# A change to a kernel

A Trainium2 kernel in Tile for eight cores. Each change is traced through the code before it is run; then its result is given, and at the end why.

## The inputs

From the reference program:

~~~python
D_MODEL = 1024
BATCH = 1
SEQ = 1024
DEPTH = 1
N_MIXERS = 2
N_HGRN = (DEPTH + N_MIXERS - 1) // N_MIXERS
N_CONV = DEPTH // N_MIXERS
HGRN_EXPAND = 128
HGRN_HEADS = D_MODEL // HGRN_EXPAND
HGRN_DK = HGRN_EXPAND
HGRN_FDIM = HGRN_HEADS * HGRN_DK
HGRN_DV = D_MODEL // HGRN_HEADS
HGRN_CHUNK = 64
CONV_WIDTH = 31
FFN_CONV_WIDTH = 3
D_FF = 2816
N_MOD = 6
EPS = 1e-6
kernel_name = "hybrid_hgrn2_conformer_convffn_adaln"
_drawn_inputs = setup_float32
def setup_float32(seed: int = 0) -> dict:
    key = jax.random.key(0)
    ks = jax.random.split(key, 24)
    D, F = D_MODEL, D_FF
    nrm = lambda k, shape, s: jax.random.normal(k, shape, jnp.float32) * s
    return {
        "x": nrm(ks[0], (BATCH, SEQ, D), 1.0),
        "c": nrm(ks[1], (BATCH, D), 1.0),
        "ada_w": nrm(ks[2], (DEPTH, D, N_MOD * D), 0.5 * D ** -0.5),
        "ada_b": nrm(ks[3], (DEPTH, N_MOD * D), 0.02),
        "pre_mix_g": 1.0 + nrm(ks[4], (DEPTH, D), 0.02),
        "post_mix_g": 1.0 + nrm(ks[5], (DEPTH, D), 0.02),
        "pre_ffn_g": 1.0 + nrm(ks[6], (DEPTH, D), 0.02),
        "post_ffn_g": 1.0 + nrm(ks[7], (DEPTH, D), 0.02),
        "hgrn_w_in": nrm(ks[8], (N_HGRN, D, 2 * HGRN_FDIM + 2 * D), D ** -0.5),
        "hgrn_lb_logits": nrm(ks[9], (DEPTH + 1, HGRN_FDIM), 1.0),
        "hgrn_gnorm_g": 1.0 + nrm(ks[10], (N_HGRN, HGRN_DV), 0.02),
        "hgrn_w_out": nrm(ks[11], (N_HGRN, D, D), D ** -0.5),
        "conv_w_in": nrm(ks[12], (N_CONV, D, 2 * D), D ** -0.5),
        "conv_b_in": nrm(ks[13], (N_CONV, 2 * D), 0.02),
        "conv_dw_w": nrm(ks[14], (N_CONV, CONV_WIDTH, D), CONV_WIDTH ** -0.5),
        "conv_dw_b": nrm(ks[15], (N_CONV, D), 0.02),
        "conv_ln_g": 1.0 + nrm(ks[16], (N_CONV, D), 0.02),
        "conv_ln_b": nrm(ks[17], (N_CONV, D), 0.02),
        "conv_w_out": nrm(ks[18], (N_CONV, D, D), D ** -0.5),
        "conv_b_out": nrm(ks[19], (N_CONV, D), 0.02),
        "ffn_w_up": nrm(ks[20], (DEPTH, D, 2 * F), D ** -0.5),
        "ffn_dw_w": nrm(ks[21], (DEPTH, FFN_CONV_WIDTH, 2 * F), FFN_CONV_WIDTH ** -0.5),
        "ffn_dw_b": nrm(ks[22], (DEPTH, 2 * F), 0.02),
        "ffn_w_down": nrm(ks[23], (DEPTH, F, D), F ** -0.5),
    }
def setup_float32(seed=0):
    import zlib
    import numpy as np
    out = dict(_drawn_inputs(seed))
    spreads = {}
    factors = {'pre_mix_g': 7.453,
     'post_mix_g': 8.0,
     'pre_ffn_g': 20.739,
     'post_ffn_g': 34.09,
     'hgrn_gnorm_g': 8.0,
     'ffn_dw_b': 21.505}
    for name, (base, spread) in spreads.items():
        noise = np.random.default_rng([zlib.crc32(name.encode()), seed]).standard_normal(out[name].shape)
        drawn = base * np.exp(spread * noise) if base else spread * noise
        out[name] = __import__('jax').numpy.asarray(drawn.astype(out[name].dtype))
    for name, factor in factors.items():
        out[name] = (out[name] * factor).astype(out[name].dtype)
    return out
def setup_inputs():
    return {k: jnp.asarray(v).astype(jnp.bfloat16) for k, v in setup_float32(0).items()}
~~~

## The kernel

This version passes the check below.

~~~python
from concourse import mybir
import concourse.bass as bass
dt = mybir.dt
BF, F32 = dt.bfloat16, dt.float32
ACT = mybir.ActivationFunctionType
ALU = mybir.AluOpType
EPS = 1e-6
GROUP = [list(range(8))]
def input_shard_spec():
    return {}
def bc(ap, axis, n):
    ap = ap.unsqueeze(axis)
    shape = list(ap.shape)
    shape[axis] = n
    return ap.to_broadcast(shape)
def kernel(tc, ins, outs):
    nc = tc.nc
    v, s, g, t, sp = nc.vector, nc.scalar, nc.gpsimd, nc.tensor, nc.sync
    x = ins["x"][0]
    ada = ins["ada_w"][0]
    w_in = ins["hgrn_w_in"][0]
    wu_d = ins["ffn_w_up"][0]
    wd_d = ins["ffn_w_down"][0]
    out = outs[0][0]
    act = s.activation
    pid = sp.partition_id()
    pid_v = v.partition_id()
    P = tc.sbuf_pool(name="P", bufs=1)
    p = P.__enter__()
    PS = tc.psum_pool(name="PS", bufs=1)
    ps = PS.__enter__()
    M = tc.sbuf_pool(name="M", bufs=1)
    m = M.__enter__()
    def pst(shape, dty, name, tag):
        return ps.tile(shape, dty, name=name, tag=tag, bufs={"pj": 3, "kv": 2}.get(tag, 1))
    def dep(inst, prev, cls):
        tc.add_manual_dep(inst.ins, prev.ins.name, mybir.DependencyInfo(cls, mybir.DependencyReason.DATA), reason="order")
        return inst
    def after(inst, prev):
        return dep(inst, prev, mybir.DependencyClass.NoSync)
    dma_chain = []
    def wload(dst, src, gate=None, depth=2):
        d = sp.dma_start(out=dst, in_=src)
        if gate is not None:
            dep(d, gate, mybir.DependencyClass.Sync)
        elif len(dma_chain) >= depth:
            dep(d, dma_chain[-depth], mybir.DependencyClass.Sync)
        dma_chain.append(d)
    NLE = "natural_log_exp_and_others"
    tab0 = s.preload_act_table_set(NLE)
    xr = m.tile([128, 1024], BF, name="xr")
    xh = m.tile([32, 1024], BF, name="xh")
    xn = m.tile([128, 1024], BF, name="xn")
    xnT = [m.tile([128, 4, 128], BF, name=f"xnT{i}") for i in range(2)]
    for h in range(2):
        sp.dma_start(out=xr[h * 64 : (h + 1) * 64, :], in_=x[bass.ds(pid * 64 + h * 512, 64), :])
    crow = p.tile([1, 128], BF, name="crow")
    sp.dma_start(out=crow[:], in_=ins["c"][0][bass.ds(pid * 128, 128)].unsqueeze(0))
    adaA = m.tile([128, 2048], BF, name="adaA")
    sp.dma_start(out=adaA[:], in_=ada[bass.ds(pid * 128, 128), 0:2048])
    adaB = m.tile([128, 4096], BF, name="adaB")
    w4 = [m.tile([128, 8, 128], BF, name=f"w4_{n}") for n in range(4)]
    def w4src(n):
        return w_in[:, bass.ds(pid * 128 + n * 1024, 128)].rearrange("(k p) c -> p k c", p=128)
    rowA = p.tile([112, 128], BF, name="rowA")
    rowB = p.tile([88, 128], BF, name="rowB")
    rowC = p.tile([59, 128], BF, name="rowC")
    dww = ins["ffn_dw_w"][0]
    def rows(dst, lo, src, eng):
        n = src.shape[0] // 128
        eng.dma_start(out=dst[lo : lo + n, :], in_=src.rearrange("(k p) -> k p", p=128))
    sp.dma_start(out=rowC[57:59, :], in_=ins["hgrn_lb_logits"][:, bass.ds(pid * 128, 128)])
    sp.dma_start(out=w4[1][:], in_=w4src(1))
    sp.dma_start(out=w4[0][:], in_=w4src(0))
    ident = p.tile([128, 128], BF, name="ident")
    v.memset(ident[:], 1.0)
    g.affine_select(out=ident[:], in_=ident[:], pattern=[[-1, 128]], compare_op=ALU.is_equal, fill=0.0, base=0, channel_multiplier=1)
    rows(rowC, 0, ins["ada_b"][0], g)
    rows(rowC, 48, ins["pre_mix_g"][0], g)
    rows(rowC, 56, ins["hgrn_gnorm_g"][0], g)
    g.dma_start(out=xh[:], in_=x.rearrange("(b t) d -> b t d", t=64)[:, 62:64, :])
    rows(rowA, 0, ins["post_mix_g"][0], g)
    rows(rowA, 8, ins["pre_ffn_g"][0], g)
    rows(rowA, 16, ins["post_ffn_g"][0], g)
    rows(rowA, 24, ins["ffn_dw_b"][0], g)
    rows(rowA, 68, dww[2], g)
    rows(rowB, 0, dww[0], g)
    rows(rowB, 44, dww[1], g)
    hT = [m.tile([128, 8, 4, 2, 64], BF, name=f"hT{i}") for i in range(2)]
    def tl(name, dty=BF, shape=(128, 512)):
        return m.tile(list(shape), dty, name=name, bufs=2)
    th = [tl("th", F32) for _ in range(2)]
    lf = [tl("lf", F32) for _ in range(2)]
    epst = p.tile([128, 1], F32, name="epst")
    v.memset(epst[:], EPS)
    one1 = p.tile([1, 1], BF, name="one1")
    v.memset(one1[:], 1.0)
    ones = p.tile([128, 128], BF, name="ones")
    v.memset(ones[:], 1.0)
    hmask = p.tile([128, 16], BF, name="hmask")
    v.memset(hmask[:], 1.0)
    v.memset(hmask[:, 0:2], 0.0)
    MS = tc.manual_schedule(engines={mybir.EngineType.PE})
    MS.__enter__()
    cps = pst([128, 1], F32, "cps", "tp")
    t.matmul(cps[:], crow[:], one1[:], start=True, stop=True)
    cT = p.tile([128, 2], F32, name="cT")
    v.tensor_copy(cT[:, 0:1], cps[:])
    v.tensor_scalar(cT[:, 1:2], cps[:], -80.0, None, ALU.max)
    ce = p.tile([128, 1], F32, name="ce")
    after(act(ce[:], cT[:, 1:2], ACT.Exp, scale=-1.0), tab0)
    v.tensor_scalar(ce[:], ce[:], 1.0, None, ALU.add)
    v.reciprocal(ce[:], ce[:])
    cond = p.tile([128, 1], BF, name="cond")
    v.tensor_mul(cond[:], cT[:, 0:1], ce[:])
    def matvec(adat, nj, name, tag="tp", prev=None):
        mp = pst([128, nj], F32, name + "ps", tag)
        for j in range(nj):
            a = t.matmul(mp[:, j : j + 1], adat[:, j * 128 : (j + 1) * 128], cond[:], start=True, stop=True)
            if prev is not None and j == 0:
                after(a, prev)
        mine = p.tile([128, nj], F32, name=name)
        v.tensor_copy(mine[:], mp[:])
        return mine, p.tile([128, 8, nj], F32, name=name + "e")
    m1, m1e = matvec(adaA, 16, "mod1")
    ssx = m.tile([128, 3], F32, name="ssx")
    jx = xn
    after(act(jx[:, 0:512], xr[:, 0:512], ACT.Square, accum_out=ssx[:, 0:1]), tab0)
    v.scalar_tensor_tensor(jx[:, 512:1024], xr[:, 512:1024], 1.0, xr[:, 512:1024], ALU.mult, ALU.mult, accum_out=ssx[:, 1:2])
    v.tensor_add(ssx[:, 2:3], ssx[:, 0:1], ssx[:, 1:2])
    act(ssx[:, 2:3], ssx[:, 2:3], ACT.Ln, bias=epst[:], scale=1.0 / 1024)
    act(ssx[:, 2:3], ssx[:, 2:3], ACT.Exp, scale=-0.5)
    v.tensor_scalar(xn[:], xr[:], ssx[:, 2:3], None, ALU.mult)
    xnp = pst([128, 8, 128], BF, "xnp", "pj")
    for k in range(8):
        lastT = t.transpose(xnp[:, k, :], xn[:, k * 128 : (k + 1) * 128], ident[:])
    v.tensor_copy(xnT[0][:], xnp[:, 0:4, :])
    s.copy(xnT[1][:], xnp[:, 4:8, :])
    def modsum(every, nj, off, name):
        mod = p.tile([128, nj], F32, name=name + "s")
        v.tensor_reduce(mod[:], every[:].rearrange("p r j -> p j r"), mybir.AxisListType.X, ALU.add)
        v.tensor_add(mod[:], mod[:], pC[:, off : off + nj])
        return mod
    def bcast(cc, dst, srct, sem):
        return cc.remote_dma_broadcast_einops(dst, srct, remote_sem=sem, repeat="R p f -> S p R f")
    hTf = [hT[i][:].rearrange("p r k h t -> p r (k h t)") for i in range(2)]
    with tc.collective(replica_groups=GROUP, shared_outs=[m1e[:], hT[0][:], hT[1][:]], sems=3, stream="ag") as cc:
        n0 = bcast(cc, m1e[:], m1[:], cc.sems[0])
        n1 = bcast(cc, hTf[0], xnT[0][:].rearrange("p k t -> p (k t)"), cc.sems[1])
        n2 = bcast(cc, hTf[1], xnT[1][:].rearrange("p k t -> p (k t)"), cc.sems[2])
        cc.wait_inc(cc.sems[0], n0, acquire=[m1e[:]])
        cc.wait_inc(cc.sems[1], n1, acquire=[hT[0][:]])
        cc.wait_inc(cc.sems[2], n2, acquire=[hT[1][:]])
    pC = p.tile([128, 59], F32, name="pC")
    tpc = pst([128, 59], BF, "tpc", "tp")
    t.transpose(tpc[:], rowC[:], ident[0:59, 0:59])
    v.tensor_copy(pC[:], tpc[:])
    xT = [p.tile([128, 8, 66], BF, name=f"xT{h}") for h in range(2)]
    xp = pst([128, 8, 128], BF, "xp", "op")
    for k in range(8):
        (t.transpose(xp[:, k, :], xr[:, k * 128 : (k + 1) * 128], ident[:]))
    for h in range(2):
        s.copy(xT[h][:, :, 2:66], xp[:, :, h * 64 : (h + 1) * 64])
    def warmup(n):
        warm = pst([128, 512], F32, "warm", "op")
        for i in range(n):
            t.matmul(warm[:], ones[:], xr[:, 0:512], start=True, stop=True)
    warmup(4)
    mod1 = modsum(m1e, 16, 0, "mod1")
    G1 = p.tile([128, 8], F32, name="G1")
    v.scalar_tensor_tensor(G1[:], mod1[:, 8:16], 1.0, pC[:, 48:56], ALU.add, ALU.mult)
    sh1 = p.tile([128, 8], BF, name="sh1")
    v.tensor_copy(sh1[:], mod1[:, 0:8])
    pbias = [p.tile([128, 1], F32, name=f"pbias{n}") for n in range(4)]
    def prep(n):
        br = pst([128, 1], F32, "br", "tp" if n % 2 else "ao")
        for k in range(8):
            t.matmul(br[:], w4[n][:, k, :], sh1[:, k : k + 1], start=(k == 0), stop=(k == 7))
        if n == 1:
            v.tensor_scalar(pbias[n][:], br[:], 0.5, None, ALU.mult)
        else:
            v.tensor_copy(pbias[n][:], br[:])
        if n >= 3:
            return g.tensor_mul(w4[n][:], w4[n][:], bc(G1[:], 2, 128))
        for k in range(8):
            last = v.tensor_scalar(w4[n][:, k, :], w4[n][:, k, :], G1[:, k : k + 1], None, ALU.mult)
        return last
    gate = prep(1)
    gate0 = prep(0)
    wload(w4[2][:], w4src(2), gate=gate)
    wload(w4[3][:], w4src(3))
    wload(adaB[:], ada[bass.ds(pid * 128, 128), 2048:6144])
    wo = p.tile([128, 8, 1024], BF, name="wo", tag="wo")
    for k in range(0, 8, 2):
        wload(wo[:, k : k + 2, :], ins["hgrn_w_out"][0, k * 128 : (k + 2) * 128, :].rearrange("(k p) c -> p k c", p=128))
    wu0 = p.tile([128, 8, 2, 1408], BF, name="wu0")
    CG = [(0, 256), (256, 512), (512, 768), (768, 1024), (1024, 1408)]
    def load_wu(w, base):
        for lo, hi in CG:
            for ab in range(2):
                c0_ = ab * 2816 + base
                wload(w[:, :, ab, lo:hi], wu_d[:, c0_ + lo : c0_ + hi].rearrange("(k p) c -> p k c", p=128))
    wu0_pieces = [(ab, lo, hi) for lo, hi in CG for ab in range(2)]
    def wu0_load(n0, n1, gate=None):
        for i, (ab, lo, hi) in enumerate(wu0_pieces[n0:n1]):
            wload(
                wu0[:, :, ab, lo:hi],
                wu_d[:, ab * 2816 + lo : ab * 2816 + hi].rearrange("(k p) c -> p k c", p=128),
                gate=gate if i == 0 else None,
            )
    wu0_load(0, 5)
    amask = m.tile([128, 128], BF, name="amask")
    smask = m.tile([128, 512], BF, name="smask")
    atm = [m.tile([128, 4, 128], BF, name=f"atm{h}") for h in range(2)]
    kis = [[m.tile([128, 8, 64], BF, name=f"ki{h}_{i}") for i in range(1, 4)] for h in range(2)]
    send = [m.tile([128, 8, 66], BF, name=f"send{h}") for h in range(2)]
    identf = p.tile([128, 128], F32, name="identf")
    g.memset(amask[:], 1.0)
    g.affine_select(out=amask[:], in_=amask[:], pattern=[[1, 128]], compare_op=ALU.is_ge, fill=0.0, base=0, channel_multiplier=-1)
    g.affine_select(out=amask[:, 64:128], in_=amask[:, 64:128], pattern=[[0, 64]], compare_op=ALU.is_ge, fill=0.0, base=-64, channel_multiplier=1)
    g.memset(smask[:], 1.0)
    g.memset(smask[:].rearrange("p (c l) -> p c l", l=64)[:, :, 0:1], 0.0)
    for h in range(2):
        g.memset(atm[h][:], 0.0)
        for i in range(2):
            g.memset(kis[h][i][:], 0.0)
    g.memset(send[0][:, 0, 0:2], 0.0)
    g.tensor_copy(identf[:], ident[:])
    lb = p.tile([128, 4], F32, name="lb")
    after(v.tensor_sub(lb[:, 0:1], pC[:, 58:59], pC[:, 57:58]), gate)
    v.tensor_scalar(lb[:, 0:1], lb[:, 0:1], 80.0, None, ALU.min)
    lastexp = act(lb[:, 0:1], lb[:, 0:1], ACT.Exp)
    v.tensor_scalar(lb[:, 0:1], lb[:, 0:1], 1.0, None, ALU.add)
    v.reciprocal(lb[:, 0:1], lb[:, 0:1])
    v.tensor_scalar(lb[:, 0:1], lb[:, 0:1], 4.54e-5, None, ALU.max)
    v.tensor_scalar(lb[:, 1:2], lb[:, 0:1], -0.5, 0.5, ALU.mult, ALU.add)
    v.tensor_scalar(lb[:, 2:3], lb[:, 0:1], 0.5, 0.5, ALU.mult, ALU.add)
    v.tensor_scalar(lb[:, 3:4], lb[:, 1:2], -1.0, None, ALU.mult)
    c1, c0, c1n = lb[:, 1:2], lb[:, 2:3], lb[:, 3:4]
    gn = p.tile([128, 1], F32, name="gn")
    v.tensor_copy(gn[:], pC[:, 56:57])
    vt = m.tile([128, 8, 128], BF, name="vt")
    S32 = []
    S16 = [m.tile([128, 4, 128], BF, name=f"S16_{i}", bufs=1) for i in range(4)]
    def proj_k(pp, n, h, k0):
        for k in range(k0, k0 + 4):
            t.matmul(pp[:], w4[n][:, k, :], hT[k // 4][:, :, k % 4, h, :], start=(k == 0), stop=(k == 7))
    def proj(n, h):
        pp = pst([128, 512], F32, "pj", "pj")
        proj_k(pp, n, h, 0)
        proj_k(pp, n, h, 4)
        return pp
    def vproj(h):
        pv = proj(2, h)
        vT = tl("qe")
        s.copy(vT[:], pv[:])
        return vT
    def vtrans(h, vT):
        vp = pst([128, 4, 128], BF, "vp", "tp")
        for b in range(4):
            t.transpose(vp[:, b, :], vT[:, b * 128 : (b + 1) * 128], ident[:])
        v.tensor_copy(vt[:, 4 * h : 4 * h + 4, :], vp[:])
    pf = [pst([128, 512], F32, "pj", "pj") for h in range(2)]
    warmup(3)
    for h in range(2):
        proj_k(pf[h], 1, h, 0)
    xhp = pst([128, 8, 32], BF, "xhp", "op")
    for k in range(8):
        (t.transpose(xhp[:, k, :], xh[:, k * 128 : (k + 1) * 128], ident[0:32, 0:32]))
    xhs = p.tile([128, 8, 34], BF, name="xhs")
    v.memset(xhs[:, :, 0:2], 0.0)
    (v.tensor_copy(xhs[:, :, 2:34], xhp[:]))
    for h in range(2):
        (v.tensor_copy(xT[h][:, :, 0:2], xhs[:, :, bass.ds(pid_v * 2 + 16 * h, 2)]))
    hm = p.tile([128, 2], BF, name="hm")
    v.tensor_copy(hm[:], hmask[:, bass.ds(pid_v * 2, 2)])
    pA = p.tile([128, 112], F32, name="pA")
    pB = p.tile([128, 88], F32, name="pB")
    for src, dst, n in ((rowA, pA, 112), (rowB, pB, 88)):
        tp = pst([128, 112], BF, "rps", "kv")
        (t.transpose(tp[:, 0:n], src[:], ident[0:n, 0:n]))
        (v.tensor_copy(dst[:], tp[:, 0:n]))
    warmup(1)
    for h in range(2):
        proj_k(pf[h], 1, h, 4)
    T = {}
    offs = {1: 0, 2: 2, 3: 5}
    oR = [p.tile([128, 8, 66], BF, name=f"oR{h}") for h in range(2)]
    S32 = []
    def tanh(key, src):
        T[key] = tl("th" if key[0] == "f" else "thq", F32)
        return act(T[key][:], src[:], ACT.Tanh, scale=0.5, bias=pbias[1][:])
    def lnf(h):
        T["lf", h] = tl("lf", F32)
        act(T["lf", h][:], T["f", h][:], ACT.Ln, scale=c1, bias=c0)
    def kk(h):
        T["kk", h] = tl("kk")
        v.tensor_scalar(T["kk", h][:], T["f", h][:], c1n, c1, ALU.mult, ALU.add)
    def scan(h):
        T["b", h] = tl("bcum", F32)
        v.tensor_tensor_scan(T["b", h][:], smask[:], T["lf", h][:], 0.0, ALU.mult, ALU.add)
    def esub(h):
        b16 = T["b", h][:].rearrange("p (c l) -> p c l", l=16)
        T["e", h] = tl("lf", F32)
        v.tensor_sub(T["e", h][:].rearrange("p (c l) -> p c l", l=16), b16, bc(b16[:, :, 7], 2, 16))
    def xfac(h):
        b4 = T["b", h][:].rearrange("p (c j l) -> p c j l", j=4, l=16)
        r = b4[:, :, :, 7]
        X = tl("X", F32, (128, 8, 18))
        for i in (1, 2, 3):
            v.tensor_sub(X[:, :, offs[i] : offs[i] + i + 1], bc(r[:, :, i], 2, i + 1), r[:, :, 0 : i + 1])
        v.tensor_copy(X[:, :, 9:13], r)
        v.tensor_sub(X[:, :, 13:17], bc(b4[:, :, 3, 15], 2, 4), r)
        v.tensor_copy(X[:, :, 17], b4[:, :, 3, 15])
        T["X", h] = X
    def exps(h):
        T["ke", h], T["E", h], T["qe", h] = tl("ke"), tl("E", F32, (128, 8, 18)), tl("qe")
        act(T["ke", h][:], T["e", h][:], ACT.Exp, scale=-1.0)
        act(T["E", h][:], T["X", h][:], ACT.Exp)
        act(T["qe", h][:], T["e", h][:], ACT.Exp)
    def silu(src, name, h):
        T[name, h] = tl(name)
        act(T[name, h][:], src[:], ACT.Silu, bias=pbias[0 if name == "qs" else 3][:])
    def v4(ap):
        return ap.rearrange("p (c j l) -> p c j l", j=4, l=16)
    def ktm(h):
        T["kt", h] = tl("kt")
        v.tensor_mul(T["kt", h][:], T["kk", h][:], T["ke", h][:])
    def kendm(h):
        T["kend", h] = tl("kend")
        v.tensor_mul(v4(T["kend", h][:]), v4(T["kt", h][:]), bc(T["E", h][:, :, 13:17], 3, 16))
    def qtm(h):
        T["qt", h] = tl("qt")
        v.tensor_mul(T["qt", h][:], T["qs", h][:], T["qe", h][:])
    def qim(h):
        T["qi", h] = tl("qi")
        g.tensor_mul(v4(T["qi", h][:]), v4(T["qt", h][:]), bc(T["E", h][:, :, 9:13], 3, 16))
    def kim(h, i, eng):
        eng.tensor_mul(
            kis[h][i - 1][:].rearrange("p c (j l) -> p c j l", l=16)[:, :, 0 : i + 1, :],
            v4(T["kt", h][:])[:, :, 0 : i + 1, :],
            bc(T["E", h][:, :, offs[i] : offs[i] + i + 1], 3, 16),
        )
    def vcopy(h, pv):
        T["vT", h] = tl("qe")
        act(T["vT", h][:], pv[:], ACT.Identity, bias=pbias[2][:])
    def vtr(h):
        vp = pst([128, 4, 128], BF, "vp", "tp")
        for b in range(4):
            t.transpose(vp[:, b, :], T["vT", h][:, b * 128 : (b + 1) * 128], ident[:])
        v.tensor_copy(vt[:, 4 * h : 4 * h + 4, :], vp[:])
    def kptr(h):
        kp = pst([128, 4, 128], BF, "kp", "tp")
        for b in range(4):
            t.transpose(kp[:, b, :], T["kend", h][:, b * 128 : (b + 1) * 128], ident[:])
        T["keT", h] = tl("keT", BF, (128, 4, 128))
        s.copy(T["keT", h][:], kp[:])
    def kvmm(h):
        T["kv", h] = []
        for half in range(2):
            kv = pst([128, 4, 128], F32, "kv", "kv")
            rows_ = slice(half * 64, half * 64 + 64)
            for b in range(4):
                t.matmul(kv[:, b, :], T["keT", h][rows_, b, :], vt[rows_, 4 * h + b, :], start=True, stop=True)
            T["kv", h].append(kv)
    def chain(h, q4):
        gi = 2 * h + q4
        S32.append(tl("S32", F32, (128, 4, 128)))
        for c in range(4):
            cc_ = 4 * q4 + c
            kvc = T["kv", h][cc_ % 2][:, cc_ // 2, :]
            cur = S32[gi][:, c, :]
            if gi == 0 and c == 0:
                v.tensor_copy(cur, kvc)
            else:
                prev = S32[gi][:, c - 1, :] if c else S32[gi - 1][:, 3, :]
                v.scalar_tensor_tensor(cur, prev, T["E", h][:, cc_, 17:18], kvc, ALU.mult, ALU.add)
    def s16(h, q4):
        s.copy(S16[2 * h + q4][:], S32[2 * h + q4][:])
    def atmm(h):
        at = pst([128, 4, 2, 4, 16], F32, "at", "ao")
        qt5 = T["qt", h][:].rearrange("p (m c j l) -> p m c j l", c=2, j=4, l=16)
        for i in (0, 3, 2, 1):
            for b in range(4):
                lhs = T["kt", h][:, b * 128 : (b + 1) * 128] if i == 0 else kis[h][i - 1][:, 2 * b : 2 * b + 2, :].rearrange("p c l -> p (c l)")
                t.matmul(at[:, b, :, i, :], lhs, qt5[:, b, :, i, :], start=True, stop=True)
        T["at", h] = at
    def atcopy(h):
        v.copy_predicated(
            atm[h][:],
            bc(amask[:].bitcast(dt.uint16), 1, 4),
            T["at", h][:].rearrange("p m c j l -> p m (c j l)"),
        )
    def opmm(h):
        op = pst([128, 512], F32, "op", "op")
        T["op", h] = op
        for b in range(4):
            for half in range(2):
                c = 8 * h + 2 * b + half
                o_ = op[:, b * 128 + half * 64 : b * 128 + half * 64 + 64]
                t.matmul(o_, vt[:, 4 * h + b, :], atm[h][:, b, half * 64 : half * 64 + 64], start=True, stop=(c == 0))
                if c:
                    t.matmul(o_, S16[(c - 1) // 4][:, (c - 1) % 4, :], T["qi", h][:, (2 * b + half) * 64 : (2 * b + half) * 64 + 64], start=False, stop=True)
        T["osq", h] = tl("osq")
        act(T["osq", h][:], op[:], ACT.Square)
    def ogm(h):
        T["og", h] = tl("og", F32)
        v.scalar_tensor_tensor(T["og", h][:], T["op", h][:], gn[:], T["gs", h][:], ALU.mult, ALU.mult)
    def ssomm(h):
        T["sso", h] = pst([128, 512], F32, "sso", "ao")
        t.matmul(T["sso", h][:], ones[:], T["osq", h][:], start=True, stop=True)
    def rsom(h):
        rso = tl("th", F32)
        T["rso", h] = rso
        act(rso[:], T["sso", h][:], ACT.Ln, bias=epst[:], scale=1.0 / 128)
        act(rso[:], rso[:], ACT.Exp, scale=-0.5)
    def sendm(h):
        v.tensor_mul(
            send[h][:, :, 2:66],
            T["og", h][:].rearrange("p (b l) -> p b l", l=64),
            T["rso", h][:].rearrange("p (b l) -> p b l", l=64),
        )
        T["sent", h] = v.tensor_copy(send[h][:, 1:8, 0:2], send[h][:, 0:7, 64:66])
        if h == 1:
            v.tensor_copy(send[1][:, 0, 0:2], send[0][:, 7, 64:66])
    def projh(n, h, part, pp=None):
        if part == 0:
            pp = pst([128, 512], F32, "pj", "pj")
        proj_k(pp, n, h, 4 * part)
        return pp
    def tab():
        s.preload_act_table_set(NLE)
    x1j = p.tile([128, 8, 2, 64], BF, name="x1j")
    h2 = [p.tile([128, 8, 66], BF, name=f"h2_{h}") for h in range(2)]
    lexp = []
    def pt(name):
        return p.tile([128, 8, 66], BF, name=name, bufs=2)
    def colnorm(sq, name):
        sp_ = pst([128, 66], F32, name + "p", "tp")
        for k in range(8):
            t.matmul(sp_[:], ones[:], sq[:, k, :], start=(k == 0), stop=(k == 7))
        rs = p.tile([128, 66], F32, name=name, bufs=2)
        act(rs[:], sp_[:], ACT.Ln, bias=epst[:], scale=1.0 / 1024)
        rsb = p.tile([128, 66], BF, name=name + "b", bufs=2)
        a = act(rsb[:], rs[:], ACT.Exp, scale=-0.5)
        lexp.append(a)
        return rsb
    lastyp = [None]
    def ymm(h):
        ysq, u = pt("ysq"), pt("u")
        for q in range(2):
            yp = pst([128, 4, 66], F32, "yp", "pj")
            for i in range(4):
                mm = 4 * q + i
                for hh in range(8):
                    lastyp[0] = t.matmul(yp[:, i, :], wo[:, hh, mm * 128 : (mm + 1) * 128], oR[h][:, hh, :], start=(hh == 0), stop=(hh == 7))
            act(ysq[:, 4 * q : 4 * q + 4, :], yp[:], ACT.Square)
            v.tensor_mul(u[:, 4 * q : 4 * q + 4, :], yp[:], bc(A1[:, 4 * q : 4 * q + 4], 2, 66))
        return ysq, u
    def post_a(h, ysq, u):
        rs1 = colnorm(ysq, "rs1")
        x1, xsq = pt("x1"), pt("xsq")
        v.tensor_mul(u[:], u[:], bc(rs1[:], 1, 8))
        v.tensor_add(x1[:], u[:], xT[h][:])
        act(xsq[:, 0:4, :], x1[:, 0:4, :], ACT.Square)
        v.tensor_mul(xsq[:, 4:8, :], x1[:, 4:8, :], x1[:, 4:8, :])
        xa = pt("ysq")
        g.tensor_mul(xa[:], x1[:], bc(A2[:], 2, 66))
        return x1, xa, xsq
    def post_b(h, x1, xa, xsq):
        z = pt("u")
        rs2 = colnorm(xsq, "rs2")
        v.tensor_mul(z[:], xa[:], bc(rs2[:], 1, 8))
        v.tensor_add(h2[h][:, 0:5, :], z[:, 0:5, :], bc(sh2[:, 0:5], 2, 66))
        g.tensor_add(h2[h][:, 5:8, :], z[:, 5:8, :], bc(sh2[:, 5:8], 2, 66))
        if h == 0:
            v.tensor_mul(h2[0][:, :, 0:2], h2[0][:, :, 0:2], bc(hm[:], 1, 8))
        g.tensor_copy(x1j[:, :, h, :], x1[:, :, 2:66])
    MS2 = tc.manual_schedule(engines={mybir.EngineType.DVE, mybir.EngineType.Activation})
    MS2.__enter__()
    tanh(("f", 0), pf[0])
    kk(0)
    tanh(("f", 1), pf[1])
    tab()
    lnf(0)
    lnf(1)
    prep(2)
    prep(3)
    kk(1)
    q0 = proj(0, 0)
    scan(0)
    esub(0)
    xfac(0)
    exps(0)
    v0 = proj(2, 0)
    vcopy(0, v0)
    ktm(0)
    kendm(0)
    s.preload_act_table_set("silu_and_others")
    silu(q0, "qs", 0)
    g0 = projh(3, 0, 0)
    vtr(0)
    kptr(0)
    projh(3, 0, 1, g0)
    kim(0, 3, v)
    kim(0, 2, v)
    kim(0, 1, g)
    qtm(0)
    qim(0)
    kvmm(0)
    silu(g0, "gs", 0)
    chain(0, 0)
    s16(0, 0)
    atmm(0)
    chain(0, 1)
    s16(0, 1)
    atcopy(0)
    q1 = proj(0, 1)
    silu(q1, "qs", 1)
    m2, m2e = matvec(adaB, 32, "mod2", "tp")
    g1 = projh(3, 1, 0)
    opmm(0)
    projh(3, 1, 1, g1)
    ssomm(0)
    silu(g1, "gs", 1)
    tab()
    rsom(0)
    scan(1)
    esub(1)
    ogm(0)
    xfac(1)
    sendm(0)
    with tc.collective(replica_groups=GROUP, shared_outs=[m2e[:], oR[0][:]], sems=2, stream="a2a0") as cc:
        n0 = bcast(cc, m2e[:], m2[:], cc.sems[0])
        n1 = cc.remote_dma_broadcast_einops(oR[0][:], send[0][:], remote_sem=cc.sems[1], rearrange="R p S f -> S p R f")
        cc.wait_inc(cc.sems[0], n0, acquire=[m2e[:]])
        cc.wait_inc(cc.sems[1], n1, acquire=[oR[0][:]])
    wu0_load(5, 9, T["sent", 0])
    v1 = proj(2, 1)
    exps(1)
    vcopy(1, v1)
    ktm(1)
    kendm(1)
    qtm(1)
    warmup(4)
    vtr(1)
    warmup(2)
    kptr(1)
    kim(1, 3, v)
    kim(1, 2, v)
    kim(1, 1, v)
    qim(1)
    warmup(2)
    kvmm(1)
    chain(1, 0)
    s16(1, 0)
    atmm(1)
    chain(1, 1)
    s16(1, 1)
    atcopy(1)
    mod2 = modsum(m2e, 32, 16, "mod2")
    A1 = p.tile([128, 8], F32, name="A1")
    v.tensor_mul(A1[:], mod2[:, 0:8], pA[:, 0:8])
    A2 = p.tile([128, 8], F32, name="A2")
    v.scalar_tensor_tensor(A2[:], mod2[:, 16:24], 1.0, pA[:, 8:16], ALU.add, ALU.mult)
    sh2 = mod2[:, 8:16]
    A3 = p.tile([128, 8], F32, name="A3")
    v.tensor_mul(A3[:], mod2[:, 24:32], pA[:, 16:24])
    yu0 = ymm(0)
    opmm(1)
    ogm(1)
    ssomm(1)
    rsom(1)
    sendm(1)
    with tc.collective(replica_groups=GROUP, shared_outs=[oR[1][:]], sems=1, stream="a2a1") as cc:
        n1 = cc.remote_dma_broadcast_einops(oR[1][:], send[1][:], remote_sem=cc.sems[0], rearrange="R p S f -> S p R f")
        cc.wait_inc(cc.sems[0], n1, acquire=[oR[1][:]])
    MS2.__exit__(None, None, None)
    NS = 10
    gt = p.tile([128, 22, 2, 64], BF, name="gt")
    nup = [0]
    lsilu = [None]
    lastup = [None]
    def ffn_up(wu, ii, i, hs, defer=None):
        tag = "op" if nup[0] % 4 == 3 else "pj"
        nup[0] += 1
        nh = len(hs)
        up = pst([128, 2, nh, 66], F32, "up", tag)
        for ab in range(2):
            for j, h in enumerate(hs):
                for k in range(8):
                    lastup[0] = t.matmul(up[:, ab, j, :], wu[:, k, ab, ii * 128 : (ii + 1) * 128], h2[h][:, k, :], start=(k == 0), stop=(k == 7))
        cv = p.tile([128, 2, nh, 64], F32, name=f"cv{nh}", bufs=10 if nh == 1 else 3)
        for ab in range(2):
            ch = i + 22 * ab
            act(cv[:, ab], up[:, ab, :, 2:66], ACT.Identity, scale=pA[:, 68 + ch : 69 + ch], bias=pA[:, 24 + ch : 25 + ch])
            v.scalar_tensor_tensor(cv[:, ab], up[:, ab, :, 1:65], pB[:, 44 + ch : 45 + ch], cv[:, ab], ALU.mult, ALU.add)
            v.scalar_tensor_tensor(cv[:, ab], up[:, ab, :, 0:64], pB[:, ch : ch + 1], cv[:, ab], ALU.mult, ALU.add)
        def gatem():
            sa = p.tile([128, nh, 64], F32, name=f"sa{nh}", bufs=4)
            a = act(sa[:], cv[:, 0], ACT.Silu)
            for le in lexp:
                after(a, le)
            lsilu[0] = a
            g.tensor_mul(gt[:, i, hs[0] : hs[0] + nh, :], sa[:], cv[:, 1])
        if defer is None:
            gatem()
        else:
            defer.append(gatem)
    post_b(0, *post_a(0, *yu0))
    M.__exit__(None, None, None)
    wu0_load(9, 10, T["sent", 1])
    L = tc.sbuf_pool(name="L", bufs=1, reuse_waits="tile")
    l = L.__enter__()
    wu1 = l.tile([128, 8, 2, 1408], BF, name="wu1")
    load_wu(wu1, 1408)
    wd = l.tile([128, 22, 1024], BF, name="wd")
    for k in range(0, 22, 2):
        wload(wd[:, k : k + 2, :], wd_d[k * 128 : (k + 2) * 128, :].rearrange("(k p) c -> p k c", p=128))
    def up_any(i, hs, defer=None):
        ffn_up(*((wu0, i) if i < 11 else (wu1, i - 11)), i, hs, defer)
    Brow = l.tile([128, 1024], F32, name="Brow")
    def brow(hh):
        bp = pst([128, 4, 128], F32, "bp", "ao")
        for q in range(4):
            t.matmul(bp[:, q, :], bc(A3[:, hh * 4 + q], 1, 128), identf[:], start=True, stop=True)
        s.copy(Brow[:, hh * 512 : (hh + 1) * 512], bp[:].rearrange("p q c -> p (q c)"))
    every = p.tile([128, 4, 8, 256], BF, name="every", tag="wo")
    ss3 = l.tile([128, 2], F32, name="ss3")
    yb = l.tile([128, 2, 512], F32, name="yb")
    y2s = [pst([128, 512], F32, "y2", "kv") for n in range(2)]
    def down(f, n):
        t.matmul(y2s[n][:], gt[:, f].rearrange("p h t -> p (h t)"), wd[:, f, n * 512 : (n + 1) * 512], start=(f == 0), stop=(f == 21))
    yu1 = ymm(1)
    later = []
    up_any(0, [0], later)
    up_any(1, [0], later)
    pa1 = post_a(1, *yu1)
    for i in range(2, 6):
        up_any(i, [0], later)
    post_b(1, *pa1)
    tab3 = after(s.preload_act_table_set("silu_and_others"), lexp[-1])
    lexp.append(tab3)
    for f in later:
        f()
    brow(0)
    for i in range(6, NS):
        up_any(i, [0])
    brow(1)
    x1t = l.tile([128, 8, 128], BF, name="x1t")
    xtp = pst([128, 8, 128], BF, "xtp", "ao")
    nd = 0
    for i in range(12):
        if i < NS:
            up_any(i, [1])
        up_any(NS + i, [0, 1])
        if i == 2:
            for q in range(8):
                t.transpose(xtp[:, q, :], x1j[:, q].rearrange("p h t -> p (h t)"), ident[:])
            v.tensor_copy(x1t[:], xtp[:])
        if i >= 5:
            for f in range(nd, nd + 2):
                for n in range(2):
                    down(f, n)
            nd += 2
    tab4 = after(s.preload_act_table_set(NLE), lsilu[0])
    for n in range(2):
        for f in range(nd, 22):
            down(f, n)
    MS.__exit__(None, None, None)
    for n in range(2):
        y2 = y2s[n]
        jk = l.tile([128, 512], BF, name="jk", bufs=1)
        act(jk[:], y2[:], ACT.Square, accum_out=ss3[:, n : n + 1])
        v.tensor_mul(yb[:, n, :], y2[:], Brow[:, n * 512 : (n + 1) * 512])
    v.tensor_add(ss3[:, 0:1], ss3[:, 0:1], ss3[:, 1:2])
    after(act(ss3[:, 0:1], ss3[:, 0:1], ACT.Ln, bias=epst[:], scale=1.0 / 1024), tab4)
    act(ss3[:, 0:1], ss3[:, 0:1], ACT.Exp, scale=-0.5)
    fin = l.tile([128, 4, 256], BF, name="fin")
    x1f = x1t[:].rearrange("p k c -> p (k c)")
    ybf = yb[:].rearrange("p k c -> p (k c)")
    with tc.collective(replica_groups=GROUP, shared_outs=[every[:]], sems=4, stream="fin") as cc:
        incs = []
        for n in range(4):
            c = slice(n * 256, (n + 1) * 256)
            v.scalar_tensor_tensor(fin[:, n, :], ybf[:, c], ss3[:, 0:1], x1f[:, c], ALU.mult, ALU.add)
            incs.append(bcast(cc, every[:, n], fin[:, n, :], cc.sems[n]))
        for n in range(4):
            cc.wait_inc(cc.sems[n], incs[n], acquire=[every[:, n]])
    for n in range(4):
        for h in range(2):
            (sp if h == 0 else s).dma_start(
                out=out[h * 512 : (h + 1) * 512, n * 256 : (n + 1) * 256].rearrange("(r t) f -> t r f", t=64),
                in_=every[h * 64 : (h + 1) * 64, n],
            )
    L.__exit__(None, None, None)
    PS.__exit__(None, None, None)
    P.__exit__(None, None, None)
~~~

## The check

Each version is built for the chip and then run in the instruction-level simulator with its race detector on. The run must end, and the outputs must be finite and agree with the reference within bounds. A version can fail by a data race, a semaphore race, a deadlock, NaN or inf, wrong values, a read of memory that it has not written, or a refusal by the build. The simulator fills memory that was never written with NaN and refuses most reads of bytes that still belong to an earlier tile. Tile gives a tile its slot at its first write; tiles of one tag take their slots in the order in which the code first writes them, while other ready work may be reordered; a deadlock over slots is found when the kernel is built. The race detector takes semaphore waits and drains, with what follows from them, as order. Queue order serves between TensorE's matmuls and transposes, except in the row-tile case below; on another engine it does not order a compute instruction's write after an earlier compute instruction's read, whatever the distance. It also counts as data races, when nothing orders them, two engines on one PSUM bank and 32-partition quadrant, reads included; two matmuls from different row tiles of one tiling mode into one bank and quadrant; and two Pool instructions in which different Q7 cores both read or both write the same 16 partitions, the cores being counted from each operand's start partition. A wait on an engine's compute instruction covers its earlier compute instructions. Most reads of SBUF or PSUM bytes last written under another tensor's name are refused, padding included.

## Change 1, to the kernel above

~~~diff
--- before.py
+++ after.py
@@ -214,7 +214,8 @@
     atm = [m.tile([128, 4, 128], BF, name=f"atm{h}") for h in range(2)]
     kis = [[m.tile([128, 8, 64], BF, name=f"ki{h}_{i}") for i in range(1, 4)] for h in range(2)]
     send = [m.tile([128, 8, 66], BF, name=f"send{h}") for h in range(2)]
-    identf = p.tile([128, 128], F32, name="identf")
+    sel = p.tile([16, 8, 128], BF, name="sel")
+    Brow = p.tile([128, 1024], F32, name="Brow")
     g.memset(amask[:], 1.0)
     g.affine_select(out=amask[:], in_=amask[:], pattern=[[1, 128]], compare_op=ALU.is_ge, fill=0.0, base=0, channel_multiplier=-1)
     g.affine_select(out=amask[:, 64:128], in_=amask[:, 64:128], pattern=[[0, 64]], compare_op=ALU.is_ge, fill=0.0, base=-64, channel_multiplier=1)
@@ -225,7 +226,9 @@
         for i in range(2):
             g.memset(kis[h][i][:], 0.0)
     g.memset(send[0][:, 0, 0:2], 0.0)
-    g.tensor_copy(identf[:], ident[:])
+    g.memset(sel[:], 1.0)
+    g.affine_select(out=sel[:], in_=sel[:], pattern=[[-2, 8], [0, 128]], compare_op=ALU.is_ge, fill=0.0, base=0, channel_multiplier=1)
+    g.affine_select(out=sel[:], in_=sel[:], pattern=[[2, 8], [0, 128]], compare_op=ALU.is_ge, fill=0.0, base=1, channel_multiplier=-1)
     lb = p.tile([128, 4], F32, name="lb")
     after(v.tensor_sub(lb[:, 0:1], pC[:, 58:59], pC[:, 57:58]), gate)
     v.tensor_scalar(lb[:, 0:1], lb[:, 0:1], 80.0, None, ALU.min)
@@ -297,7 +300,7 @@
         T["kk", h] = tl("kk")
         v.tensor_scalar(T["kk", h][:], T["f", h][:], c1n, c1, ALU.mult, ALU.add)
     def scan(h):
-        T["b", h] = tl("bcum", F32)
+        T["b", h] = m.tile([128, 512], F32, name="bcum", bufs=3)
         v.tensor_tensor_scan(T["b", h][:], smask[:], T["lf", h][:], 0.0, ALU.mult, ALU.add)
     def esub(h):
         b16 = T["b", h][:].rearrange("p (c l) -> p c l", l=16)
@@ -365,7 +368,7 @@
             T["kv", h].append(kv)
     def chain(h, q4):
         gi = 2 * h + q4
-        S32.append(tl("S32", F32, (128, 4, 128)))
+        S32.append(m.tile([128, 4, 128], F32, name="bcum", bufs=3))
         for c in range(4):
             cc_ = 4 * q4 + c
             kvc = T["kv", h][cc_ % 2][:, cc_ // 2, :]
@@ -404,7 +407,7 @@
         T["osq", h] = tl("osq")
         act(T["osq", h][:], op[:], ACT.Square)
     def ogm(h):
-        T["og", h] = tl("og", F32)
+        T["og", h] = tl("th", F32)
         v.scalar_tensor_tensor(T["og", h][:], T["op", h][:], gn[:], T["gs", h][:], ALU.mult, ALU.mult)
     def ssomm(h):
         T["sso", h] = pst([128, 512], F32, "sso", "ao")
@@ -445,20 +448,21 @@
         a = act(rsb[:], rs[:], ACT.Exp, scale=-0.5)
         lexp.append(a)
         return rsb
-    lastyp = [None]
-    def ymm(h):
-        ysq, u = pt("ysq"), pt("u")
+    def ymm_pe(h):
+        yps = []
         for q in range(2):
             yp = pst([128, 4, 66], F32, "yp", "pj")
             for i in range(4):
                 mm = 4 * q + i
                 for hh in range(8):
-                    lastyp[0] = t.matmul(yp[:, i, :], wo[:, hh, mm * 128 : (mm + 1) * 128], oR[h][:, hh, :], start=(hh == 0), stop=(hh == 7))
-            act(ysq[:, 4 * q : 4 * q + 4, :], yp[:], ACT.Square)
-            v.tensor_mul(u[:, 4 * q : 4 * q + 4, :], yp[:], bc(A1[:, 4 * q : 4 * q + 4], 2, 66))
-        return ysq, u
-    def post_a(h, ysq, u):
-        rs1 = colnorm(ysq, "rs1")
+                    t.matmul(yp[:, i, :], wo[:, hh, mm * 128 : (mm + 1) * 128], oR[h][:, hh, :], start=(hh == 0), stop=(hh == 7))
+            yps.append(yp)
+        return pt("ysq"), pt("u"), yps
+    def ysqm(ysq, yps, q):
+        act(ysq[:, 4 * q : 4 * q + 4, :], yps[q][:], ACT.Square)
+    def um(u, yps, q):
+        v.tensor_mul(u[:, 4 * q : 4 * q + 4, :], yps[q][:], bc(A1[:, 4 * q : 4 * q + 4], 2, 66))
+    def post_a(h, rs1, u):
         x1, xsq = pt("x1"), pt("xsq")
         v.tensor_mul(u[:], u[:], bc(rs1[:], 1, 8))
         v.tensor_add(x1[:], u[:], xT[h][:])
@@ -476,6 +480,17 @@
         if h == 0:
             v.tensor_mul(h2[0][:, :, 0:2], h2[0][:, :, 0:2], bc(hm[:], 1, 8))
         g.tensor_copy(x1j[:, :, h, :], x1[:, :, 2:66])
+    def brow():
+        hp = pst([16, 128], BF, "hp", "tp")
+        t.transpose(hp[:], hl[:].rearrange("p k s -> p (k s)"), ident[:])
+        hlT = p.tile([16, 128], BF, name="hlT")
+        s.copy(hlT[:], hp[:])
+        return hlT
+    def brow2(hlT, hh):
+        bp = pst([128, 4, 128], F32, "bp", "ao")
+        for q in range(4):
+            t.matmul(bp[:, q, :], sel[:, hh * 4 + q, :], hlT[:], start=True, stop=True)
+        s.copy(Brow[:, hh * 512 : (hh + 1) * 512], bp[:].rearrange("p q c -> p (q c)"))
     MS2 = tc.manual_schedule(engines={mybir.EngineType.DVE, mybir.EngineType.Activation})
     MS2.__enter__()
     tanh(("f", 0), pf[0])
@@ -518,6 +533,9 @@
     q1 = proj(0, 1)
     silu(q1, "qs", 1)
     m2, m2e = matvec(adaB, 32, "mod2", "tp")
+    with tc.collective(replica_groups=GROUP, shared_outs=[m2e[:]], sems=1, stream="mod2") as cc:
+        n0 = bcast(cc, m2e[:], m2[:], cc.sems[0])
+        cc.wait_inc(cc.sems[0], n0, acquire=[m2e[:]])
     g1 = projh(3, 1, 0)
     opmm(0)
     projh(3, 1, 1, g1)
@@ -529,35 +547,6 @@
     esub(1)
     ogm(0)
     xfac(1)
-    sendm(0)
-    with tc.collective(replica_groups=GROUP, shared_outs=[m2e[:], oR[0][:]], sems=2, stream="a2a0") as cc:
-        n0 = bcast(cc, m2e[:], m2[:], cc.sems[0])
-        n1 = cc.remote_dma_broadcast_einops(oR[0][:], send[0][:], remote_sem=cc.sems[1], rearrange="R p S f -> S p R f")
-        cc.wait_inc(cc.sems[0], n0, acquire=[m2e[:]])
-        cc.wait_inc(cc.sems[1], n1, acquire=[oR[0][:]])
-    wu0_load(5, 9, T["sent", 0])
-    v1 = proj(2, 1)
-    exps(1)
-    vcopy(1, v1)
-    ktm(1)
-    kendm(1)
-    qtm(1)
-    warmup(4)
-    vtr(1)
-    warmup(2)
-    kptr(1)
-    kim(1, 3, v)
-    kim(1, 2, v)
-    kim(1, 1, v)
-    qim(1)
-    warmup(2)
-    kvmm(1)
-    chain(1, 0)
-    s16(1, 0)
-    atmm(1)
-    chain(1, 1)
-    s16(1, 1)
-    atcopy(1)
     mod2 = modsum(m2e, 32, 16, "mod2")
     A1 = p.tile([128, 8], F32, name="A1")
     v.tensor_mul(A1[:], mod2[:, 0:8], pA[:, 0:8])
@@ -566,12 +555,54 @@
     sh2 = mod2[:, 8:16]
     A3 = p.tile([128, 8], F32, name="A3")
     v.tensor_mul(A3[:], mod2[:, 24:32], pA[:, 16:24])
-    yu0 = ymm(0)
+    hl = p.tile([128, 8, 2], BF, name="hl")
+    v.tensor_copy(hl[:, :, 0], A3[:])
+    v.tensor_sub(hl[:, :, 1], A3[:], hl[:, :, 0])
+    sendm(0)
+    with tc.collective(replica_groups=GROUP, shared_outs=[oR[0][:]], sems=1, stream="a2a0") as cc:
+        n1 = cc.remote_dma_broadcast_einops(oR[0][:], send[0][:], remote_sem=cc.sems[0], rearrange="R p S f -> S p R f")
+        cc.wait_inc(cc.sems[0], n1, acquire=[oR[0][:]])
+    wu0_load(5, 10, T["sent", 0])
+    v1 = proj(2, 1)
+    exps(1)
+    vcopy(1, v1)
+    ktm(1)
+    kendm(1)
+    qtm(1)
+    warmup(2)
+    hlT = brow()
+    vtr(1)
+    brow2(hlT, 0)
+    kptr(1)
+    kim(1, 3, v)
+    kim(1, 2, v)
+    kim(1, 1, v)
+    qim(1)
+    brow2(hlT, 1)
+    kvmm(1)
+    chain(1, 0)
+    s16(1, 0)
+    atmm(1)
+    ysq0, u0, yps0 = ymm_pe(0)
+    ysqm(ysq0, yps0, 0)
+    ysqm(ysq0, yps0, 1)
+    chain(1, 1)
+    s16(1, 1)
+    um(u0, yps0, 0)
+    um(u0, yps0, 1)
+    rs1_0 = colnorm(ysq0, "rs1")
+    atcopy(1)
+    warmup(2)
     opmm(1)
+    pa0 = post_a(0, rs1_0, u0)
+    warmup(2)
+    ssomm(1)
+    warmup(1)
+    post_b(0, *pa0)
     ogm(1)
-    ssomm(1)
     rsom(1)
     sendm(1)
+    warmup(2)
     with tc.collective(replica_groups=GROUP, shared_outs=[oR[1][:]], sems=1, stream="a2a1") as cc:
         n1 = cc.remote_dma_broadcast_einops(oR[1][:], send[1][:], remote_sem=cc.sems[0], rearrange="R p S f -> S p R f")
         cc.wait_inc(cc.sems[0], n1, acquire=[oR[1][:]])
@@ -607,9 +638,7 @@
             gatem()
         else:
             defer.append(gatem)
-    post_b(0, *post_a(0, *yu0))
     M.__exit__(None, None, None)
-    wu0_load(9, 10, T["sent", 1])
     L = tc.sbuf_pool(name="L", bufs=1, reuse_waits="tile")
     l = L.__enter__()
     wu1 = l.tile([128, 8, 2, 1408], BF, name="wu1")
@@ -619,34 +648,31 @@
         wload(wd[:, k : k + 2, :], wd_d[k * 128 : (k + 2) * 128, :].rearrange("(k p) c -> p k c", p=128))
     def up_any(i, hs, defer=None):
         ffn_up(*((wu0, i) if i < 11 else (wu1, i - 11)), i, hs, defer)
-    Brow = l.tile([128, 1024], F32, name="Brow")
-    def brow(hh):
-        bp = pst([128, 4, 128], F32, "bp", "ao")
-        for q in range(4):
-            t.matmul(bp[:, q, :], bc(A3[:, hh * 4 + q], 1, 128), identf[:], start=True, stop=True)
-        s.copy(Brow[:, hh * 512 : (hh + 1) * 512], bp[:].rearrange("p q c -> p (q c)"))
     every = p.tile([128, 4, 8, 256], BF, name="every", tag="wo")
     ss3 = l.tile([128, 2], F32, name="ss3")
     yb = l.tile([128, 2, 512], F32, name="yb")
     y2s = [pst([128, 512], F32, "y2", "kv") for n in range(2)]
     def down(f, n):
         t.matmul(y2s[n][:], gt[:, f].rearrange("p h t -> p (h t)"), wd[:, f, n * 512 : (n + 1) * 512], start=(f == 0), stop=(f == 21))
-    yu1 = ymm(1)
     later = []
-    up_any(0, [0], later)
-    up_any(1, [0], later)
-    pa1 = post_a(1, *yu1)
-    for i in range(2, 6):
+    for i in range(4):
+        up_any(i, [0], later)
+    ysq1, u1, yps1 = ymm_pe(1)
+    for q in range(2):
+        ysqm(ysq1, yps1, q)
+        um(u1, yps1, q)
+    up_any(4, [0], later)
+    up_any(5, [0], later)
+    pa1 = post_a(1, colnorm(ysq1, "rs1"), u1)
+    for i in range(6, 8):
         up_any(i, [0], later)
     post_b(1, *pa1)
     tab3 = after(s.preload_act_table_set("silu_and_others"), lexp[-1])
     lexp.append(tab3)
     for f in later:
         f()
-    brow(0)
-    for i in range(6, NS):
+    for i in range(8, NS):
         up_any(i, [0])
-    brow(1)
     x1t = l.tile([128, 8, 128], BF, name="x1t")
     xtp = pst([128, 8, 128], BF, "xtp", "ao")
     nd = 0
~~~

### Trace

1. Hunks in the diff's order.
 - `identf` leaves pool P; `sel` [16,8,128] and `Brow` [128,1024] F32 enter it.
 - Pool memset and two `affine_select`s on `sel` replace the `identf` copy.
 - `scan` and `chain` share the name "bcum" with three slots; "S32" goes.
 - `og` moves to name "th".
 - `ymm` splits into `ymm_pe`, `ysqm` and `um`; `post_a` takes a finished `rs1`.
 - `brow` and `brow2` use PSUM tags "tp" and "ao".
 - The mod2 broadcast gets its own collective, with one semaphore; a2a0 keeps one.
 - The middle is reordered: modsum and `hl` go before `sendm(0)`, `wu0_load(5, 10)`; `brow`, `ymm_pe(0)`, `post_a(0)` and `post_b(0)` are interleaved with half 1, and warmups (tag "op") are placed anew.
 - The later `post_b(0)`, `wu0_load(9, 10)` and old `brow` go; `ymm_pe(1)` moves after four `up_any` calls.

2. Is `sel` the right selector? The first select keeps p - 2k >= 0, the second 1 - p + 2k >= 0. For k=0 rows 0 and 1 stay, for k=3 rows 6 and 7, for k=7 rows 14 and 15. `hl` holds a bf16 high part at s=0 and the remainder at s=1; "p (k s)" gives column 2k+s, which becomes row 2k+s after the transpose. `sel[:, k, :]` against `hlT` therefore yields high plus low of A3[c,k] on each output partition, as the old identity product did. Operands are 16-partition SBUF bf16 with PSUM output, and PSUM `hp` is bf16 for a bf16 transpose. Values hold.

3. Can "bcum" run out? First writes are scan(0), chain(0,0), chain(0,1), scan(1), chain(1,0), chain(1,1), six tiles over three slots. scan(1) needs b0, whose readers `esub(0)` and `xfac(0)` are earlier on DVE. chain(1,0) needs S32[0], read by `s16(0, 0)` and by chain(0,1). chain(1,1) can take the slot of scan(1)'s tile, whose readers `esub(1)` and `xfac(1)` are earlier on DVE. All those readers precede the write that needs the slot.

4. Does "th" with two slots serve `og` too? Writes run f0, f1, rso0, og0, og1, rso1. f0 and f1 end with `kk` and `lnf`; rso0 and og0 end in `sendm(0)`, before `ogm(1)`. The slots come free in time.

5. Space: M loses og (4096) and S32 (4096) and gains 2048. P gains 2048 + 4096 + 256 + 32 and loses 512, so P+M shrinks by 224 bytes. L loses 4096 for Brow while P grows 5920, so P+L grows 1824; a sum of the tiles gives about 203,000 of roughly 213,000 usable. There is room.

6. Is the early mod2 traffic sound? `m2` is copied out of PSUM, broadcast, then `cc.wait_inc(cc.sems[0], n0, acquire=[m2e[:]])` precedes modsum. DVE now stands at modsum before `sendm(0)`, but a peer's `m2` depends on nothing in send[0] or oR[0], so no cross-core cycle arises there. `lastyp` has no remaining reader; `wu0_load(9, 10, T["sent", 1])` is replaced by the wider earlier load.

7. Tag "tp" order: mod2ps, hp, vp(1), kp(1), rs1p, rs2p. hp is read by the ACT copy to `hlT`, which follows `vcopy(1)`; vp is read by the DVE copy to `vt`; kp by the ACT copy to `keT`. Each reader comes before the next writer in the code and depends only on earlier PE work. Tag "ao": sso(0), bp, bp, at(1), sso(1); readers are rsom(0), two Brow copies, and `atcopy(1)`, which precedes `ssomm(1)`. Tag "pj": the two yp tiles take slots whose silu readers are already past. These tags close.

8. Tag "op" has one slot, by `{"pj": 3, "kv": 2}.get(tag, 1)`. Its tiles from a2a0 on: warm(2), warm(2) before `opmm(1)`, op(1), then warm again. The new lines are:
 `opmm(1)` / `pa0 = post_a(0, rs1_0, u0)` / `warmup(2)` / `ssomm(1)` / `warmup(1)` / `post_b(0, *pa0)` / `ogm(1)`.
 What must finish before the warm tile following `opmm(1)` can have the bank? op(1) has two readers: `act(T["osq", h][:], op[:], ACT.Square)` inside opmm, and `T["op", h][:]` in `ogm(1)`. The latter is written five calls later.

9. Could `ogm(1)` still run first? The Vector engine is under `tc.manual_schedule(engines={mybir.EngineType.DVE, mybir.EngineType.Activation})`, and `MS2.__exit__` comes only after the a2a1 collective. Its order is therefore `post_a(0)`, then `post_b(0)`, then `ogm(1)`. In `post_b`, `v.tensor_mul(z[:], xa[:], bc(rs2[:], 1, 8))` needs `rs2 = colnorm(xsq, "rs2")`, whose eight `t.matmul(sp_[:], ...)` are TensorE work. Had `post_b` no TensorE part, DVE could simply drain down to `ogm(1)`.

10. TensorE is under MS, which is open until after the last `down`. Its order is opmm(1), warmup(2), sso(1), warmup(1), rs2 matmuls. The chain is then:
 - the warm matmul waits for op(1) to be released, hence for `ogm(1)`;
 - `ogm(1)` stands behind the z multiply on DVE;
 - the z multiply waits for `rs2`, hence for the rs2 matmuls;
 - those stand behind the warm matmul on TensorE.
 That closes a cycle. Another bank cannot help: "op" has one slot, and warm always asks for tag "op". The previous kernel had `opmm(1)` directly followed by `ogm(1)` with no warmup between, and `opmm(0)` and `ogm(0)` also had none, so this arrangement is new.

11. Does a release possibly exclude the ogm read? A slot's release depends on all accessors of the tile, and `ogm(1)` is an accessor. If the slot were handed over early, the multiply would read bytes of warm, a worse fault rather than a pass.

12. Remaining places. The second `warmup(1)` hits the same slot. The final `warmup(2)`, after `sendm(1)`, comes after `ogm(1)`, so it would be harmless. In the later half, `ymm_pe(1)` writes two yp tiles while up tiles in "pj" are read by cv work; their `gatem` parts are deferred but the PSUM reads are not, so no hold there. `xsq`, `u` and `ysq` have two buffers each and are reused in write order. The PSUM reads of yp by Square and `um` are on different engines on one bank, ordered by Tile within the tile; the Trainium skill's PSUM page says such reads collide if unordered, but here dependencies order them.

13. Weighing: the arithmetic, space and other tags stand. The one fault, the warmup after `opmm(1)` wanting a bank whose last reader is queued behind work that needs TensorE past that warmup, holds on every schedule allowed by the two manual orders. The build's slot analysis should meet it before any simulation, so a deadlock is the forecast.

Verdict before the run: it deadlocks (chance of passing: 4 in 100).

### Result

The version deadlocked.

~~~text
concourse.bass_interp.DeadlockException: Deadlock detected!
Tile every_970 (needed by I-2211, InstRemoteDMABroadcastHostgenTriggerAnt from kernel.py::708) is waiting for a slot of tag 'wo' of pool 'P' (bufs=1); all of that tag's slots are held by wo_291.
Tile warm_899 (needed by I-900, InstMatmult from kernel.py::167) is waiting for a slot of tag 'op' of pool 'PS' (bufs=1); all of that tag's slots are held by op_872.
If the tiles on a line above must be live at the same time, raise bufs= for their tag or give some of them another tag.
Core 0, ins I-901, InstMatmult from kernel.py::167 deadlocked waiting for instruction I-900, InstMatmult from kernel.py::167 to start in instruction I-901
Core 0, ins I-903, InstMatmult from kernel.py::414 deadlocked waiting for instruction I-901, InstMatmult from kernel.py::167 to start in instruction I-903
Core 0, ins I-905, InstMatmult from kernel.py::167 deadlocked waiting for instruction I-900, InstMatmult from kernel.py::167 to start in instruction I-905
Core 0, ins I-905, InstMatmult from kernel.py::167 deadlocked waiting for instruction I-903, InstMatmult from kernel.py::414 to start in instruction I-905
Core 0, ins I-908, InstMatmult from kernel.py::444 deadlocked waiting for instruction I-905, InstMatmult from kernel.py::167 to start in instruction I-908
Core 0, ins I-909, InstMatmult from kernel.py::444 deadlocked waiting for instruction I-908, InstMatmult from kernel.py::444 to start in instruction I-909
Core 0, ins I-910, InstMatmult from kernel.py::444 deadlocked waiting for instruction I-909, InstMatmult from kernel.py::444 to start in instruction I-910
Core 0, ins I-913, InstMatmult from kernel.py::444 deadlocked waiting for instruction I-912, InstMatmult from kernels/tile_own_2
~~~

## Trying a fix

Step 10 found it: `warm_899` (I-900) waits for tag 'op', held by `op_872`; the colnorm matmuls from line 444 (I-908 on) stand behind it. The 'wo' line is likely a consequence. `ogm(1)` must precede both warmups; moving it keeps them and the interleaving.

~~~diff
--- before.py
+++ after.py
@@ -596,9 +596,9 @@
     opmm(1)
     pa0 = post_a(0, rs1_0, u0)
+    ogm(1)
     warmup(2)
     ssomm(1)
     warmup(1)
     post_b(0, *pa0)
-    ogm(1)
     rsom(1)
     sendm(1)
~~~

`ogm(1)` now stands behind only `post_a(0)` on the Vector engine, and that needs no TensorE work after `opmm(1)`, so op(1) is released before `post_b(0)`. The "th" writes keep their order, og1 before rso1, and no space changes. The deadlock may have hidden a fault in the new collective or in `sel`; the recount of the other tags closes, so a pass is likely. Chance of passing: 85 in 100.

The patched version passed the check.

The pass confirms that the patch cures the fault and that no second one that the check reports hid behind it. "must precede both warmups" is too strict: by the two manual orders, `ogm(1)` written after both warmups but before `post_b(0)` would close no cycle either, since the warm matmul would then wait for a Vector instruction that needs no later TensorE work. That placement was not run. "stands behind only `post_a(0)`" is false: `atcopy(1)` and the `um` calls also come earlier on the Vector engine. The patch gives up starting `post_b(0)` ahead of `ogm(1)`. The patched version was not run on a chip.

## Why change 1 failed

A one-slot PSUM tile gives up its bank only after its last access, here that of its last reader, `ogm(1)`. Under two manual orders, that reader must not stand behind work that needs a TensorE instruction placed after the next tile's first write. `{"pj": 3, "kv": 2}.get(tag, 1)` gives "op" its one slot, and `warmup` always takes it.

In the first kernel `ogm(1)` directly followed `opmm(1)`, and `post_b(0)` came after `MS2.__exit__`.

On a chip. The build stops while the instructions are being ordered, so no program exists and nothing reaches a chip.

The trace in hindsight. The forecast was right. Steps 8 to 10 decided it: one "op" slot, the DVE order, then the TensorE order closing the loop.

Step 8 is false in one count: "The latter is written five calls later". After `opmm(1)` come `post_a`, `warmup`, `ssomm`, `warmup`, `post_b` and then `ogm(1)`, so it is the sixth; five calls stand between. The cycle does not rest on it. Step 5's total of about 203,000 bytes is too low: before padding, the printed tile shapes sum to about 208,000 for P and L, so room remains but less of it.

Step 2 overstates in "as the old identity product did". The old product carried A3 in F32, while `hl` holds a bf16 high part and a remainder rounded to bf16, so the new sum is only close to A3. The patched version's pass shows that it stays within the bounds.

The failure left the doubts about "th" and "tp" open. The patched version passed with those lines unchanged, so they hold in the check.

To carry over. When a filler matmul whose tile has the same tag is inserted between a PSUM tile's write and its last read, and the tag has no other free slot, check under manual order whether that reader is queued behind work needing TensorE instructions after the filler.
